# A change to a kernel

A Trainium2 kernel in raw Bass. Each change is traced through the code before it is run; then its result is given, and at the end why.

## The inputs

From the reference program:

~~~python
D_MODEL = 1024
BATCH = 1
SEQ = 512
DEPTH = 2
EPS = 1e-6
ROPE_THETA = 10000.0
NEG = -1e30
TINY = 1e-30
Q_BLOCK = 128
NSA_HEADS = 8
NSA_KV_GROUPS = 2
NSA_HEAD_DIM = 64
CMP_BLOCK = 32
CMP_STRIDE = 16
CMP_HIDDEN = 4 * NSA_HEAD_DIM
SLC_BLOCK = 64
SLC_TOPK = 16
N_LOCAL_FORCED = 2
FORCE_BONUS = 1e4
SLC_Q_BLOCK = 64
WINDOW = 512
MLA_HEADS = 8
MLA_Q_LORA = 256
MLA_KV_LORA = 128
MLA_NOPE = 64
MLA_ROPE = 32
MLA_V = 64
D_FF = 4 * D_MODEL
NSA_Q_COLS = NSA_HEADS * NSA_HEAD_DIM
NSA_KV_COLS = 2 * NSA_KV_GROUPS * NSA_HEAD_DIM
NSA_GATE_COLS = 3 * NSA_HEADS
IN_SPLITS = (NSA_Q_COLS, NSA_KV_COLS, NSA_KV_COLS, NSA_KV_COLS, NSA_GATE_COLS,
             MLA_Q_LORA, MLA_KV_LORA, MLA_ROPE, D_MODEL, D_MODEL)
IN_COLS = sum(IN_SPLITS)
kernel_name = 'hybrid_nsa_mla_gated_block'
_gather_bg = jax.vmap(jax.vmap(lambda t, i: t[i]))
_drawn_inputs = setup_inputs
def setup_inputs(seed: int = 0) -> dict:
    key = jax.random.key(seed)
    ks = jax.random.split(key, 20)
    L = DEPTH
    hd = NSA_HEAD_DIM
    def nrm(k, shape, scale):
        return jax.random.normal(k, shape, jnp.float32) * scale
    def gain(k, shape):
        return 1.0 + nrm(k, shape, 0.02)
    return {
        'x': nrm(ks[0], (BATCH, SEQ, D_MODEL), 1.0),
        'attn_norm': gain(ks[1], (L, D_MODEL)),
        'w_in': nrm(ks[2], (L, D_MODEL, IN_COLS), D_MODEL ** -0.5),
        'cmp_pe': nrm(ks[3], (L, 2, CMP_BLOCK, hd), 0.1),
        'cmp_w1': nrm(ks[4], (L, 2, CMP_BLOCK * hd, CMP_HIDDEN), (CMP_BLOCK * hd) ** -0.5),
        'cmp_w2': nrm(ks[5], (L, 2, CMP_HIDDEN, hd), CMP_HIDDEN ** -0.5),
        'nsa_w_o': nrm(ks[6], (L, NSA_Q_COLS, D_MODEL), NSA_Q_COLS ** -0.5),
        'mla_q_norm': gain(ks[7], (L, MLA_Q_LORA)),
        'mla_kv_norm': gain(ks[8], (L, MLA_KV_LORA)),
        'mla_w_uq': nrm(ks[9], (L, MLA_Q_LORA, MLA_HEADS * (MLA_NOPE + MLA_ROPE)), MLA_Q_LORA ** -0.5),
        'mla_w_ukv': nrm(ks[10], (L, MLA_KV_LORA, MLA_HEADS * (MLA_NOPE + MLA_V)), MLA_KV_LORA ** -0.5),
        'mla_w_o': nrm(ks[11], (L, MLA_HEADS * MLA_V, D_MODEL), (MLA_HEADS * MLA_V) ** -0.5),
        'w_out': nrm(ks[12], (L, D_MODEL, D_MODEL), D_MODEL ** -0.5),
        'mlp_norm': gain(ks[13], (L, D_MODEL)),
        'w_up': nrm(ks[14], (L, D_MODEL, D_FF), D_MODEL ** -0.5),
        'w_down': nrm(ks[15], (L, D_FF, D_MODEL), D_FF ** -0.5),
        'final_norm': gain(ks[16], (D_MODEL,)),
    }
def setup_inputs(seed=0):
    import zlib
    import numpy as np
    out = dict(_drawn_inputs(seed))
    spreads = {}
    factors = {'attn_norm': 8.0,
     'cmp_pe': 2.711,
     'mla_q_norm': 8.0,
     'mla_kv_norm': 8.0,
     'final_norm': 2.846}
    for name, (base, spread) in spreads.items():
        noise = np.random.default_rng([zlib.crc32(name.encode()), seed]).standard_normal(out[name].shape)
        drawn = base * np.exp(spread * noise) if base else spread * noise
        out[name] = jnp.asarray(drawn.astype(out[name].dtype))
    for name, factor in factors.items():
        out[name] = (out[name] * factor).astype(out[name].dtype)
    return out
~~~

## The kernel

This version passes the check below. Parts that the changes do not touch are left out, as marked.

~~~python
from contextlib import ExitStack
import concourse.bass as bass
from concourse import mybir
F32 = mybir.dt.float32
R32 = mybir.dt.float32r
BF16 = mybir.dt.bfloat16
ACT = mybir.ActivationFunctionType
ALU = mybir.AluOpType
AX = mybir.AxisListType
P = 128
L = 2
S = 512
# ... lines 13 to 136 left out
class Chain:
    def __init__(self, eng, sem):
        self.eng, self.sem, self.n = eng, sem, 0
    def restart(self):
        self.eng.sem_clear(self.sem)
        self.n = 0
    def mark(self, ins):
        ins.then_inc(self.sem, 1)
        self.n += 1
    def wait(self):
        self.eng.wait_ge(self.sem, self.n)
def build(nc, units, units_n, params, x_in, tables, cf32, cmasks, gates_dram, out):
    ctx = ExitStack()
    with ctx:
# ... lines 151 to 154 left out
        def sem(name):
            return ctx.enter_context(nc.semaphore(name))
# ... lines 157 to 169 left out
        on = sb("on", [P, 2, 3, S], R32)
        vblk = sb("vblk", [P, 2, 4, P], R32)
        F = sb("F", [P, 8, S], F32)
# ... lines 173 to 178 left out
        constb = sb("constb", [P, 3, P], BF16)
# ... lines 180 to 204 left out
        identb, causal = constb[:, 0, :], constb[:, 1, :]
        cmask = constb[:, 2, :].rearrange("p (q n) -> p q n", q=QT)
# ... lines 207 to 213 left out
        def sems(*names):
            return [sem(n) for n in names]
        eps = small[:, 0, 16:17]
        tbf = E[:, 3:5, :].rearrange("p a n -> p (a n)")
        half_out = [E[:, 4, :], E[:, 5, :], Y[:, 0, :], Y[:, 1, :], rs[:, :], kpe[:, :], E[:, 0, :], E[:, 1, :]]
        final = [F[:, 4, :], F[:, 5, :], F[:, 6, :], F[:, 7, :], F[:, 0, :], F[:, 1, :], Y[:, 0, :], Y[:, 1, :]]
        def wslot(u):
            return narrow[:, SN[u] % 2] if u in SN else wsplit[:, BN[u] % 2]
        def staged(u):
            return stage_n[:, SN[u] % 2, :] if u in SN else stage[:, BN[u] % 2, :]
        def split_begins(eng, l, u, f=0):
            if u in SN:
                eng.wait_ge(s_wn[SN[u] % 2], l * (8 * NS) + (SN[u] // 2 + 1) * 16)
            else:
                eng.wait_ge(s_w[BN[u] % 2], l * (8 * NB) + f * (16 * KT) + (BN[u] // 2 + 1) * 16)
            eng.wait_ge(s_wused, l * NU + f * U_QUARTER + (earlier(u) + 1 + WUSED0))
        def split_rounded(eng, l, u, f=0):
            if u in SN:
                eng.wait_ge(s_whin, l * NS + (SN[u] + 1))
            else:
                eng.wait_ge(s_whi, l * NB + f * U_QUARTER + (BN[u] + 1))
        def split_done(eng, l, u, f=0):
            if u in SN:
                eng.wait_ge(s_wlon[SN[u] % 2], l * (NS // 2) + (SN[u] // 2 + 1))
            else:
                eng.wait_ge(s_wlo[BN[u] % 2], l * (NB // 2) + f * KT + (BN[u] // 2 + 1))
        def g_tile(t):
            return PS[BANK[t]]
        def last_tile(n):
            return PS[LAST_BANKS[n % 4]]
        def b_tile(m):
            return (SB + TP)[m % 4]
        def pt_view(slot, c, qt):
            if qt < 3:
                t = PT[:, slot, c, 0:QT * PT_STEP].rearrange("p (k n) -> p k n", n=PT_STEP)
                return t[:, 0:qt + 1, qt * P:(qt + 1) * P]
            t = PT[:, slot, c, P:P + QT * PT_STEP].rearrange("p (k n) -> p k n", n=PT_STEP)
            return t[:, 0:QT, 2 * P:3 * P]
        def tp_view(i, qt):
            return TP[i][:, 0:(qt + 1) * P].rearrange("p (k n) -> p k n", n=P)
        def closes(j):
            t, e, br, qt = JOBS[j]
            if qt > 0 or (j < NSA_NJ and br == 0):
                return None
            return (0 if j < NSA_NJ else HEADS) + 2 * t + e
        def o_place(n, c):
            tile, half = n // 2, slice(64 * (n % 2), 64 * (n % 2) + 64)
            return on[half, c, tile, :] if tile < 3 else xg[half, c, tile, :]
        def prob(j, w):
            return F[:, PROB_ROWS[j % len(PROB_ROWS)], 0:w]
        s_const, s_init = sems("s_const", "s_init")
        s_params = sem("s_params")
        s_x = sems("s_x0", "s_x1", "s_x2", "s_x3")
        s_w = sems("s_w0", "s_w1")
        s_wn = sems("s_wn0", "s_wn1")
        s_whi, s_whin = sems("s_whi", "s_whin")
        s_wlon = sems("s_wlon0", "s_wlon1")
        s_wlo = sems("s_wlo0", "s_wlo1")
        s_wused = sem("s_wused")
        s_first = sem("s_first")
        s_gfree = sem("s_gfree")
        s_par = sem("s_par")
        s_sq, s_sqadd = sems("s_sq", "s_sqadd")
        s_eps = sem("s_eps")
        s_ms, s_rms, s_rec, s_diag, s_spread, s_rs = sems("s_ms", "s_rms", "s_rec", "s_diag", "s_spread", "s_rs")
        s_tab = sem("s_tab")
        s_xhi, s_xlo = sems("s_xhi", "s_xlo")
        s_cosd, s_rot, s_roped = sems("s_cosd", "s_rot", "s_roped")
        s_rhi, s_rlo, s_kl = sems("s_rhi", "s_rlo", "s_kl")
        s_vhi, s_vlo = sems("s_vhi", "s_vlo")
        s_cc, s_tb, s_tbhi, s_tblo = sems("s_cc", "s_tb", "s_tbhi", "s_tblo")
        s_tgT, s_tg, s_gt = sems("s_tgT", "s_tg", "s_gt")
        s_pe1, s_swap, s_kpe = sems("s_pe1", "s_swap", "s_kpe")
        s_csq, s_cms, s_crms, s_cdiag, s_cspread = sems("s_csq", "s_cms", "s_crms", "s_cdiag", "s_cspread")
        s_cf, s_chi, s_clo = sems("s_cf", "s_chi", "s_clo")
        s_ty = sem("s_ty")
        s_gst = sems("s_gst0", "s_gst1")
        s_ald = sems("s_ald0", "s_ald1")
        s_gld = sems("s_gld0", "s_gld1", "s_gld2", "s_gld3")
        s_hcp, s_hsum, s_ht, s_hs = sems("s_hcp", "s_hsum", "s_ht", "s_hs")
        s_hT, s_hThi = sems("s_hT", "s_hThi")
        s_kchi = sem("s_kchi")
        s_cs, s_cmax, s_cexp, s_cw = sems("s_cs", "s_cmax", "s_cexp", "s_cw")
        s_cT, s_cThi = sems("s_cT", "s_cThi")
        s_scores, s_max, s_exp, s_rsum, s_scl = sems("s_scores", "s_max", "s_exp", "s_rsum", "s_scl")
        s_trans, s_phi, s_plo = sems("s_trans", "s_phi", "s_plo")
        s_pv = sem("s_pv")
        s_ohi, s_ofree, s_olo = sems("s_ohi", "s_ofree", "s_olo")
        s_mready, s_mhi, s_mlo = sems("s_mready", "s_mhi", "s_mlo")
        s_mab, s_mg, s_mghi, s_mglo = sems("s_mab", "s_mg", "s_mghi", "s_mglo")
        s_hsq, s_hhi, s_hlo = sems("s_hsq", "s_hhi", "s_hlo")
        s_fin, s_out = sems("s_fin", "s_out")
        s_stand = sem("s_stand")
        s_carry = sem("s_carry")
        s_dvec = sem("s_dvec")
        block = ctx.enter_context(nc.Block())
        @block.sync
        def _(sp):
            def load(n, eng_slot):
                sp.dma_start(stage[:, eng_slot, :], units[bass.ds(n, 1)].rearrange("o p n -> (o p) n")).then_inc(s_w[eng_slot], 16)
            def load_narrow(n, slot):
                sp.dma_start(stage_n[:, slot, :], units_n[bass.ds(n, 1)].rearrange("o p n -> (o p) n")).then_inc(s_wn[slot], 16)
            for slot in range(2):
                if slot == 1:
                    sp.wait_ge(s_x[2], 16)
                sp.dma_start(stage[:, slot, :], units[slot]).then_inc(s_w[slot], 16)
            sp.wait_ge(s_x[3], 16)
            for slot in range(2):
                sp.dma_start(stage_n[:, slot, :], units_n[slot]).then_inc(s_wn[slot], 16)
            with sp.Fori(0, L) as l:
                for u in range(U_MLP):
                    if u == U_OUT:
                        sp.wait_ge(s_wused, l * NU + (U_OUT + WUSED0))
                        for slot in range(2):
                            load_narrow(l * NS + (NS + slot), slot)
                    if u in BN:
                        split_done(sp, l, u)
                        load(l * NB + (BN[u] + 2), BN[u] % 2)
                    elif SN[u] < NS - 2:
                        split_done(sp, l, u)
                        load_narrow(l * NS + (SN[u] + 2), SN[u] % 2)
                with sp.Fori(0, QUARTERS * KT) as i:
                    for y in range(2):
                        b = BN[U_MLP] + y
                        sp.wait_ge(s_wlo[b % 2], l * (NB // 2) + i + (b // 2 + 1))
                        load(l * NB + i * 2 + (b + 2), b % 2)
# ... lines 340 to 347 left out
        def _(pool):
            pool.dma_start(par_all[:, :], params).then_inc(s_params, 16)
            pool.memset(ones[:, :], 1.0).then_inc(s_init, 1)
            pool.memset(vblk[:, :, :, :].bitcast(F32), 0.0).then_inc(s_init, 1)
            pool.wait_ge(s_x[1], 16)
            pool.dma_start(constf[:, :, :], cf32).then_inc(s_const, 16)
            pool.dma_start(F[:, 4, 0:3 * P].rearrange("p (c n) -> p c n", c=3), cmasks).then_inc(s_const, 16)
            pool.dma_start(rope[:, :, :], tables).then_inc(s_const, 16)
            pool.wait_ge(s_const, 48)
            with pool.Fori(0, L) as l:
                def key_rest(br):
                    pool.wait_ge(s_rhi, l * 6 + (br + 1))
                    for gr in range(2):
                        src = F[64 * gr:64 * gr + 64, 4 + (br + 1) % 2, :]
# ... lines 362 to 380 left out
                def output_rest(n, scaled):
# ... lines 382 to 384 left out
                    pool.tensor_tensor(o_place(n, 1), F[half_, 5, :], F[half_, 4, :], ALU.add)\
# ... lines 386 to 436 left out
                def load_late_gate(m):
# ... lines 438 to 442 left out
                    pool.dma_start(F[:, m % 4, :], gates_dram[KT + m]).then_inc(s_gld[m % 4], 16)
                for m in range(4):
                    load_late_gate(m)
                for m in range(KT):
# ... lines 447 to 451 left out
                    pool.tensor_tensor(H[:, 1, m, :], F[:, 6 + m % 2, :], H[:, 0, m, :], ALU.subtract).then_inc(s_mglo, 1)
                with pool.Fori(0, QUARTERS) as f:
                    for m in range(KT):
# ... lines 455 to 457 left out
                        pool.tensor_tensor(F[:, m % 2, :], Y[:, m % 2, :], Y[:, m % 2, :], ALU.mult)\
                            .then_inc(s_hsq, 1)
        @block.scalar
        def _(act):
# ... lines 462 to 464 left out
            def square(n, m, x_ready, gain):
# ... lines 466 to 468 left out
                act.activation(F[:, m % 2 if m > 0 else 2, :], x[:, m, :], ACT.Square).then_inc(s_sq, 1)
# ... lines 470 to 478 left out
            act.wait_ge(s_eps, 1)
# ... lines 480 to 486 left out
            with act.Fori(0, L) as l:
                def emptied(t):
                    act.wait_ge(s_gfree, l * NG + (TILE[t] + 1 + GFREE0))
                def swap(r):
# ... lines 491 to 493 left out
                    for q in range(4):
                        o = q ^ 1
                        ins = act.activation(F[32 * q:32 * q + 32, r % 2, :], g_tile(ROPED[r])[32 * o:32 * o + 32, :], ACT.Copy)
                    ins.then_inc(s_rot, 1)
                def q_hi(t):
                    act.wait_ge(s_roped, l * 7 + (t + 4))
                    q = F[:, 4 + (t + 3) % 2, :]
                    act.activation(QS[0:64, 2 * t, :], q[0:64], ACT.Copy, scale=NSA_SCALE)
                    act.activation(QS[64:128, 2 * t + 1, :], q[64:128], ACT.Copy, scale=NSA_SCALE).then_inc(s_rhi, 1)
                def k_hi(br):
                    act.wait_ge(s_roped, l * 7 + (2 + br))
                    for gr in range(2):
                        k = F[64 * gr:64 * gr + 64, 4 + (br + 1) % 2, :]
# ... lines 507 to 517 left out
                def copies(kind):
                    if kind == 0:
                        act.wait_ge(s_roped, l * 7 + 1)
                        src = F[:, 4, :]
# ... lines 522 to 537 left out
                def swap_key():
                    act.wait_ge(s_pe1, l + 1)
                    act.activation(F[64:96, 6, :], kpe[96:128, :], ACT.Copy)
                    act.activation(F[96:128, 6, :], kpe[64:96, :], ACT.Copy).then_inc(s_swap, 1)
# ... lines 542 to 553 left out
                def hidden_copy(kind):
                    act.wait_ge(s_wused, l * NU + (UNIT["W1", 4 * kind + 3] + 1 + WUSED0))
                    act.activation(F[0:64, 6, 256 * kind:256 * kind + 256], O[kind][64:128, 0:256], ACT.Copy)\
                        .then_inc(s_hcp, 1)
                def hidden_tanh(kind):
                    cols = slice(256 * kind, 256 * kind + 256)
                    act.wait_ge(s_hsum, l * 2 + (kind + 1))
                    act.activation(F[0:64, 6, cols], F[0:64, 7, cols], ACT.Tanh, scale=0.5).then_inc(s_ht, 1)
# ... lines 562 to 570 left out
                        act.activation(dst, src, ACT.Copy, scale=0.5).then_inc(s_hThi, 1)
                def kc_hi():
                    act.wait_ge(s_wused, l * NU + (UNIT["W2K", 0] + 1 + WUSED0))
                    act.activation(kcmp[:, 0, :], g_tile(("W2K", 0))[:, 0:64], ACT.Copy).then_inc(s_kchi, 1)
                def vc_hi():
                    act.wait_ge(s_wused, l * NU + (UNIT["W2V", 0] + 1 + WUSED0))
                    for b in range(4):
                        rows = slice(32 * b, 32 * b + 32)
                        src = g_tile(("W2V", 0))[rows, 0:2 * HD].rearrange("p (g n) -> p g n", g=2)
                        ins = act.activation(vblk[rows, :, b, 0:HD], src, ACT.Copy)
                    ins.then_inc(s_kchi, 1)
                def compressed_exp(i):
                    act.wait_ge(s_kpe, l + 1)
                    act.wait_ge(s_cmax, l * 2 + (i + 1))
                    act.activation(E[:, 3 + i, :], F[:, 4 + i, :], ACT.Exp).then_inc(s_cexp, 1)
                def compressed_hi(gr):
                    act.wait_ge(s_cT, l * 2 + (gr + 1))
                    act.activation(pcT[:, gr, 0, :], g_tile(("WT", gr))[:, :], ACT.Copy).then_inc(s_cThi, 1)
                def probs_hi(j):
                    hp, qt = j // QT, JOBS[j][3]
                    act.wait_ge(s_trans, l * NJ + (j + 1))
                    if hp >= 2:
                        act.wait_ge(s_pv, l * NHP + (hp - 1))
                    act.activation(pt_view(hp % 2, 0, qt), tp_view(j % 2, qt), ACT.Copy).then_inc(s_phi, 1)
                def exps(i):
                    w = (JOBS[i][3] + 1) * P
                    act.wait_ge(s_max, l * NJ + (i + 1))
                    act.activation(prob(i, w), SB[i % 2][:, 0:w], ACT.Exp, bias=nmx[:, i % 4:i % 4 + 1],
                                   accum_out=sums[:, i % 4:i % 4 + 1]).then_inc(s_exp, 1)
                def output_hi(j, n):
                    half_ = slice(64 * (n % 2), 64 * (n % 2) + 64)
                    act.wait_ge(s_pv, l * NHP + (j // QT + 1))
                    if n >= 2:
                        act.wait_ge(s_olo, l * NHEAD + (n - 1))
                    if n == 6:
                        act.wait_ge(s_wused, l * NU + (UNIT["GATE", NGATE - 1] + 1 + WUSED0))
                    act.activation(F[half_, 4, :], O[n % 2][64:128, :], ACT.Copy)
                    act.activation(o_place(n, 0), O[n % 2][0:64, :], ACT.Copy).then_inc(s_ohi, 1)
                def gate_tanh(i):
                    emptied(("GATE", i))
                    act.activation(Y[:, i % 2, :], Y[:, i % 2, :], ACT.Tanh, scale=0.5).then_inc(s_ty, 1)
                def mla_begin(p):
                    act.wait_ge(s_scores, l * NJ + QK_AFTER[p])
                    if p < 2:
                        for e in range(2):
                            ins = act.activation(MK[64:128, p, e, 0, :], kpe[64:128, :], ACT.Copy)
                        ins.then_inc(s_mhi, 1)
                def mla_q(p, e):
                    emptied(("MQ", p, e))
                    act.activation(MQ[:, p % 2, e, 0, :], E[:, e, :], ACT.Copy).then_inc(s_mhi, 1)
                def mla_k(p):
                    act.wait_ge(s_mready, l * 12 + (3 * p + 3))
                    for e in range(2):
                        ins = act.activation(MK[0:64, p % 2, e, 0, :], g_tile(("MK", p, 0))[64 * e:64 * e + 64, :], ACT.Copy)
                    ins.then_inc(s_mhi, 1)
                def mla_v(p):
                    act.wait_ge(s_pv, l * NHP + V_AFTER[p])
                    act.wait_ge(s_wused, l * NU + (UNIT["MLA", p] + 1 + WUSED0))
                    src = g_tile(("MV", p, 0))[:, :].rearrange("p (a n) -> p a n", n=HD)
# ... lines 630 to 636 stand in the diff
                    if u in BN and item != ("GATE", FIRST_GATE - 1):
                        split_hi(l, BIG[BN[u] + 2])
                    if u == 0:
                        spread(l * 2)
                    if name == "VC":
                        copies(0)
                    if name == "KS":
                        blocks_hi(0)
                    if item == ("V", 0):
                        k_hi(0)
                        copies(1)
                    if name == "KW":
                        blocks_hi(1)
                    if item == ("V", 1):
                        v_hi()
                        k_hi(1)
                    if item == ("CQ", 0):
                        q_hi(0)
                    if item == ("CQ", 1):
                        q_hi(1)
                    if name == "CQ":
                        c_square(i)
                    if item == ("Q", 2):
                        c_root()
                    if name == "MISC":
                        q_hi(2)
                        swap_key()
                    if item == ("Q", 3):
                        nsa_gates()
                        hidden_copy(0)
                        hidden_tanh(0)
                    if item in ROPED:
                        swap(ROPED.index(item))
                    if item == ("GATE", 0):
                        hidden_hi(0)
                        split_hi(l, UNIT["W2K", 0])
                        q_hi(3)
                    if item == ("GATE", 2):
                        kc_hi()
                    if item == ("W1", 7):
                        hidden_copy(1)
                        hidden_tanh(1)
                    if name == "GATE":
                        gate_tanh(i)
                    for n in SMALL_AT.get(item, []):
                        split_hi(l, SMALL[n])
                act.wait_ge(s_cspread, l * 2 + 2)
                for i in range(STEPS):
                    if 0 <= i - LAG_SPLIT < NJ:
                        probs_hi(i - LAG_SPLIT)
                    if i < NJ:
                        exps(i)
                    if i == 0:
                        hidden_hi(1)
                    if i in (2, 4):
                        compressed_exp(i // 4)
                    if i == 3:
                        vc_hi()
# ... lines 695 to 715 left out
                    if 10 <= i < 13:
                        c_hi(i - 10)
                for m in range(KT):
                    if m % 2 == 1:
                        split_hi(l, U_WB + m // 2 + 2)
                    act.wait_ge(s_mg, l * KT + (m + 1))
                    act.activation(H[:, 0, m, :], F[:, 6 + m % 2, :], ACT.Copy).then_inc(s_mghi, 1)
                for m in range(KT):
                    split_hi(l, U_OUT + m + 2)
                    square(l * 2 + 1, m, l * NG + (G_OUT + m + 1 + GFREE0), par[:, PR_MLP + m:PR_MLP + m + 1])
                def up(f):
                    for m in range(KT):
                        if isinstance(f, int) and m == 0:
                            root(l * 2 + 1)
                        split_hi(l, U_MLP + m + 2, f)
                        if isinstance(f, int) and m == 0:
                            spread(l * 2 + 1)
                        act.wait_ge(s_gfree, l * NG + f * U_QUARTER + (G_MLP + m + 1 + GFREE0))
                        act.activation(H[:, 0, m, :], Y[:, m % 2, :], ACT.Square).then_inc(s_hhi, 1)
                up(0)
                with act.Fori(0, QUARTERS - 1) as f:
                    for m in range(KT):
                        split_hi(l, U_MLP + KT + m + 2, f)
                    up(f + 1)
                for m in range(KT):
                    if m < KT - 1:
                        split_hi(l, NU - KT + m + 2)
                    square(l * 2 + 2, m, (l + 1) * NG + (GFREE0 - KT + m + 1), nextgain[:, m:m + 1])
                split_hi(l, NU + 1)
            root(L * 2)
        @block.vector
        def _(dve):
            chain = Chain(dve, s_dvec)
            def split_lo(l, u, f=0):
                split_rounded(dve, l, u, f)
                dve.tensor_tensor(wslot(u)[:, 1, :], staged(u), wslot(u)[:, 0, :], ALU.subtract)\
                    .then_inc(s_wlon[SN[u] % 2] if u in SN else s_wlo[BN[u] % 2], 1)
            def rest(out_ap, full, scale, hi):
                return dve.scalar_tensor_tensor(out_ap, full, scale, hi, ALU.mult, ALU.subtract)
            def norm_sum(n, m, gain):
                dve.wait_ge(s_sq, n * KT + (m + 1))
                if m > 0:
                    if m > 1:
                        dve.wait_ge(s_sqadd, n * KT + m)
                    dve.tensor_tensor(F[:, 2, :], F[:, 2, :], F[:, m % 2, :], ALU.add).then_inc(s_sqadd, 2 if m == 1 else 1)
                dve.wait_ge(s_xhi, n * KT + (m + 1))
                rest(xg[:, 1, m, :], x[:, m, :], gain, xg[:, 0, m, :]).then_inc(s_xlo, 1)
            def norm_diagonals(n):
                dve.wait_ge(s_rms, n + 1)
                dve.reciprocal(rc[:, 0, :], rc[:, 1, :]).then_inc(s_rec, 1)
                dve.wait_ge(s_const, 48)
                dve.wait_ge(s_rec, n + 1)
                dve.tensor_tensor(F[:, 3, :].rearrange("p (q n) -> p q n", q=QT), ident.unsqueeze(1).broadcast_to([P, QT, P]),
                                  rc[:, 0, :].unsqueeze(2).broadcast_to([P, QT, P]), ALU.mult).then_inc(s_diag, 1)
            dve.sem_inc(s_gfree, GFREE0)
            dve.memset(eps, EPS).then_inc(s_eps, 1)
            dve.wait_ge(s_params, 16)
            split_lo(0, 0)
            for m in range(KT):
                norm_sum(0, m, par_all[:, PR_ATTN + m:PR_ATTN + m + 1])
            split_lo(0, 1)
            dve.wait_ge(s_const, 48)
            dve.tensor_copy(constb[:, :, :].rearrange("p c n -> p (c n)"), F[:, 4, 0:3 * P]).then_inc(s_init, 1)
            with dve.Fori(0, L) as l:
                def evac(tile, unit, dst):
                    dve.wait_ge(s_wused, l * NU + (UNIT[unit] + 1 + WUSED0))
                    dve.tensor_tensor(dst, g_tile(tile)[:, :], rs[:, :], ALU.mult).then_inc(s_gfree, 1)
                def own(item):
                    dve.wait_ge(s_gfree, l * NG + (TILE[item] + 1 + GFREE0))
                def q_lo(t):
                    dve.wait_ge(s_rhi, l * 6 + (t + 3))
                    q = F[:, 4 + (t + 3) % 2, :]
                    rest(QS[64:128, 2 * t, :], q[0:64], NSA_SCALE, QS[0:64, 2 * t, :])
                    rest(QS[0:64, 2 * t + 1, :], q[64:128], NSA_SCALE, QS[64:128, 2 * t + 1, :]).then_inc(s_rlo, 1)
                def cosines(r):
                    dve.wait_ge(s_wused, l * NU + (UNIT[ROPED[r]] + 1 + WUSED0))
                    dve.wait_ge(s_tab, l + 1)
                    if r >= 2:
                        dve.wait_ge(s_roped, l * 7 + (r - 1))
                    dve.tensor_tensor(F[:, 2 + r % 2, :], g_tile(ROPED[r])[:, :], cosR, ALU.mult).then_inc(s_cosd, 1)
                def rotated(r):
                    dve.wait_ge(s_rot, l * 7 + (r + 1))
                    dve.tensor_tensor(F[:, r % 2, :], F[:, r % 2, :], sinR, ALU.mult).then_inc(s_gfree, 1)
                    if r == 2:
                        dve.wait_ge(s_cc, l * 2 + 1)
                    if r in (3, 4):
                        dve.wait_ge(s_kl, l * 2 + (r - 2))
                    if r in (5, 6):
                        dve.wait_ge(s_rlo, l * 4 + (r - 4))
                    own(ROPED[r])
                    dve.tensor_tensor(F[:, 4 + r % 2, :], F[:, 2 + r % 2, :], F[:, r % 2, :], ALU.add).then_inc(s_roped, 1)
                def v_lo():
                    dve.wait_ge(s_vhi, l + 1)
                    for tt in range(QT):
                        src = SB[tt // 2][:, 256 * (tt % 2):256 * (tt % 2) + 256].rearrange("p (a n) -> p a n", n=HD)
                        both = VN[:, tt, :, :, :].rearrange("p b g n -> p (b g) n")
                        ins = rest(both[:, :, HD:P], src, rc[:, 0, tt:tt + 1], both[:, :, 0:HD])
                    ins.then_inc(s_vlo, 1)
                def blocks(kind):
                    dve.wait_ge(s_cc, l * 2 + (kind + 1))
                    if kind == 1:
                        dve.wait_ge(s_tblo, l * 2 + 1)
                    tb = tbf.rearrange("p (j g n) -> p j g n", j=16, g=2)
                    dve.memset(tb[:, :, :, N_CMP:NC], 0.0)
                    tok = E[:, 1:3, :].rearrange("p g (n r) -> p r g n", r=16)[:, 0:16:2]
                    for hf in range(2):
                        pe = par[:, PR_PE + 16 * kind + 8 * hf:PR_PE + 16 * kind + 8 * hf + 8]
                        pe = pe.unsqueeze(2).unsqueeze(3).broadcast_to([P, 8, 2, N_CMP])
                        ins = dve.tensor_tensor(tb[:, 8 * hf:8 * hf + 8, :, 0:N_CMP], tok[:, :, :, hf:hf + N_CMP], pe,
                                                ALU.add)
                    ins.then_inc(s_tb, 1)
                def blocks_lo(kind):
                    dve.wait_ge(s_tbhi, l * 2 + (kind + 1))
                    dve.tensor_tensor(TB[:, kind, :, 1, :], tbf.rearrange("p (j n) -> p j n", j=16), TB[:, kind, :, 0, :],
                                      ALU.subtract)\
                        .then_inc(s_tblo, 1)
                def key_products():
                    own(("MISC", 0))
                    dve.tensor_tensor(kpe[64:128, :], E[64:128, 5, :], tabM[64:128, :], ALU.mult).then_inc(s_pe1, 1)
                def key_sum():
                    dve.wait_ge(s_swap, l + 1)
                    dve.tensor_tensor(kpe[64:128, :], kpe[64:128, :], F[64:128, 6, :], ALU.add).then_inc(s_kpe, 1)
                def nsa_gates():
                    dve.wait_ge(s_tg, l + 1)
                    dve.tensor_scalar(gt[:, :, :], gt[:, :, :], 0.5, 0.5, ALU.mult, ALU.add).then_inc(s_gfree, 1)
# ... lines 841 to 861 left out
                def hidden_sum(kind):
                    cols = slice(256 * kind, 256 * kind + 256)
                    dve.wait_ge(s_hcp, l * 2 + (kind + 1))
                    dve.tensor_tensor(F[0:64, 7, cols], O[kind][0:64, 0:256], F[0:64, 6, cols], ALU.add).then_inc(s_hsum, 1)
                def hidden(kind):
                    cols = slice(256 * kind, 256 * kind + 256)
                    dve.wait_ge(s_ht, l * 2 + (kind + 1))
                    dve.scalar_tensor_tensor(F[0:64, 7, cols], F[0:64, 6, cols], 1.0, F[0:64, 7, cols], ALU.add, ALU.mult)\
# ... lines 870 to 893 left out
                def compressed_max(i):
# ... lines 895 to 899 left out
                    ins = dve.tensor_tensor(F[:, 4 + i, :].rearrange("p (a n) -> p a n", n=NC), sc,
# ... lines 901 to 944 left out
                def output_lo(n):
                    half_ = slice(64 * (n % 2), 64 * (n % 2) + 64)
                    dve.wait_ge(s_ohi, l * NHEAD + (n + 1))
                    dve.tensor_tensor(F[half_, 5, :], O[n % 2][0:64, :], o_place(n, 0), ALU.subtract)\
# ... lines 949 to 1089 left out
                for m in range(KT):
# ... lines 1091 to 1095 left out
                    dve.scalar_tensor_tensor(F[:, 4 + m % 2, :], F[:, m % 4, :], 1.0, b_tile(m)[:, :], ALU.add, ALU.mult)\
# ... lines 1097 to 1103 left out
                    dve.tensor_tensor(F[:, 6 + m % 2, :], F[:, 4 + m % 2, :], half_out[m], ALU.add).then_inc(s_mg, 1)
# ... lines 1105 to 1110 left out
                def up(f):
                    for m in range(KT):
# ... lines 1113 to 1123 left out
                        dve.tensor_tensor(H[:, 1, m, :], F[:, m % 2, :], H[:, 0, m, :], ALU.subtract).then_inc(s_hlo, 1)
# ... lines 1125 to 1144 left out
        def _(pe):
# ... lines 1146 to 1159 left out
            def mean_square(n):
                pe.wait_ge(s_sqadd, n * KT + KT)
                for tt in range(QT):
                    ins = pe.matmul(SB[1][:, tt:tt + 1], F[:, 2, tt * P:(tt + 1) * P], ones[:, 0:1], start=True, stop=True)
                ins.then_inc(s_ms, 1)
            def spread(n):
                pe.wait_ge(s_diag, n + 1)
                pe.matmul(SB[0][:, :], ones[:, :], F[:, 3, :], start=True, stop=True).then_inc(s_spread, 1)
            pe.sem_inc(s_wused, WUSED0)
            with pe.Fori(0, L) as l:
# ... lines 1170 to 1181 left out
                    unit(u)
                    for tt in range(QT):
                        dst = SB[tt // 2][:, 256 * (tt % 2):256 * (tt % 2) + 256]
                        for k in range(4):
                            a, b = rows(xg, 4 * hf + k), wtile(u, k, 256)
                            cols = slice(tt * P, (tt + 1) * P)
                            pe.matmul(dst, a(0)[:, cols], b(0), start=hf == 0 and k == 0 and tt % 2 == 0, stop=False,
                                      skip_group_check=True)
                            pe.matmul(dst, a(0)[:, cols], b(1), start=False, stop=False, skip_group_check=True)
                            ins = pe.matmul(dst, a(1)[:, cols], b(0), start=False, stop=hf == 1 and k == 3,
                                            skip_group_check=True)
                    ins.then_inc(s_wused, 1)
                def gates_T():
                    free(("GT", 0))
                    pe.wait_ge(s_pe1, l + 1)
                    pe.sem_inc(s_carry, 1)
                    for tt in range(QT):
                        ins = pe.transpose(g_tile(("GT", 0))[:, 24 * tt:24 * tt + 24], E[0:24, 5, tt * P:(tt + 1) * P],
                                           ident[0:24, 0:24])
                    ins.then_inc(s_tgT, 1)
                def hidden(i):
                    kind, u = i // 4, UNIT["W1", i]
                    if i % 4 == 0:
                        pe.wait_ge(s_tblo, l * 2 + (kind + 1))
                    unit(u)
                    for c in range(4):
                        j = 4 * (i % 4) + c
                        for b in range(2):
                            ins = pe.matmul(O[kind][:, 0:256], TB[:, kind, j, :, :].rearrange("p c n -> p (c n)"), wtile(u, c, 256)(b),
                                            start=j == 0 and b == 0, stop=j == 15 and b == 1)
                    ins.then_inc(s_wused, 1)
                def hidden_T(kind):
                    free(("HT", kind))
                    pe.wait_ge(s_hs, l * 2 + (kind + 1))
                    pe.sem_inc(s_carry, 1)
                    for c in range(2):
                        ins = pe.transpose(g_tile(("HT", kind))[:, 64 * c:64 * c + 64],
                                           F[0:64, 7, 256 * kind + P * c:256 * kind + P * c + P], ident[0:64, 0:64])
                    ins.then_inc(s_hT, 1)
                def compressed_keys():
                    unit(UNIT["W2K", 0])
                    free(("W2K", 0))
                    emptied(("HT", 0))
                    for c in range(2):
                        ins = three(g_tile(("W2K", 0))[:, 0:64], wtile(UNIT["W2K", 0], c), lambda b: HK[:, b, c, :],
                                    c == 0, c == 1)
                    ins.then_inc(s_wused, 1)
                def compressed_values():
                    unit(UNIT["W2V", 0])
                    free(("W2V", 0))
                    emptied(("HT", 1))
                    for gr in range(2):
                        for c in range(2):
                            ins = three(g_tile(("W2V", 0))[:, 64 * gr:64 * gr + 64], lambda b: HV[:, b, c, gr, :],
                                        wtile(UNIT["W2V", 0], c, 64), c == 0, c == 1)
                    ins.then_inc(s_wused, 1)
                def compressed_scores(i, piece):
                    dst, q2 = g_tile(("CS", i)), piece // 4
                    qt = 2 * i + q2
                    if piece == 0:
                        free(("CS", i))
                        emptied(("W2K", 0))
                        pe.wait_ge(s_rlo, l * 4 + 4)
                    for h in (2 * (piece % 4), 2 * (piece % 4) + 1):
                        for c in range(2):
                            pe.matmul(dst[:, q2 * 256 + h * NC:q2 * 256 + (h + 1) * NC],
                                      QS[:, h, qt * P:(qt + 1) * P], kcmp[:, c, (h // 4) * NC:(h // 4 + 1) * NC],
                                      start=(piece == 0 and h == 0 and c == 0), stop=False, skip_group_check=True)
                    if piece % 4 == 3:
                        ins = pe.matmul(dst[:, q2 * 256:(q2 + 1) * 256], identb,
                                        cmask[:, qt, :].unsqueeze(1).broadcast_to([P, HEADS, NC]),
                                        start=False, stop=(q2 == 1), skip_group_check=True)
                    if piece == 7:
                        ins.then_inc(s_cs, 1)
                def weights_T(gr):
                    free(("WT", gr))
                    pe.wait_ge(s_cw, l * 2 + 2)
                    for qt in range(QT):
                        cols = (qt % 2) * 256 + gr * P
                        ins = pe.transpose(g_tile(("WT", gr))[:, qt * P:(qt + 1) * P], E[:, 3 + qt // 2, cols:cols + P],
                                           ident)
                    ins.then_inc(s_cT, 1)
                def c_mean_squares():
                    free(("CM", 0))
                    pe.wait_ge(s_csq, l * 3 + 3)
                    for kind, tiles in enumerate(((0, 1), (2,))):
                        for tt in range(QT):
                            for c in tiles:
                                ins = pe.matmul(g_tile(("CM", 0))[:, QT * kind + tt:QT * kind + tt + 1],
                                                csq[:, c, tt * P:(tt + 1) * P], ones[:, 0:1], start=c == tiles[0],
                                                stop=c == tiles[-1])
                    ins.then_inc(s_cms, 1)
                def c_spread(kind):
                    free(("CB", kind))
                    pe.wait_ge(s_cdiag, l + 1)
                    pe.matmul(g_tile(("CB", kind))[:, :], ones[:, :], csq[:, kind, :], start=True, stop=True)\
                        .then_inc(s_cspread, 1)
                def gate(i, piece):
                    u, dst = UNIT["GATE", i], g_tile(("GATE", i))[:, :]
                    if piece == 0:
                        unit(u)
                        free(("GATE", i))
                    for k in (2 * piece, 2 * piece + 1):
                        ins = three(dst, wtile(u, k), rows(xg, k), k == 0, k == KT - 1)
                    if piece == PIECES - 1:
                        ins.then_inc(s_wused, 1)
                def mla(p, piece):
                    u = UNIT["MLA", p]
                    if piece == 0:
                        pe.wait_ge(s_clo, l * 3 + 3)
                        unit(u)
                    free(tile_of(("MLA", p), piece))
                    dst = g_tile(tile_of(("MLA", p), piece))
                    if piece < 2:
                        for k in range(2):
                            ins = three(dst[:, :], wtile(u, 2 * k + piece), rows(cn, k), k == 0, k == 1)
                        ins.then_inc(s_mready, 1)
                    elif piece == 2:
                        three(dst[:, :], wtile(u, 4), rows(cn, 2), True, True).then_inc(s_mready, 1)
                    else:
                        for tt in range(QT):
                            ins = three(dst[:, tt * P:(tt + 1) * P], lambda c: cn[:, c, 2, tt * P:(tt + 1) * P],
                                        wtile(u, 5), True, True)
                        ins.then_inc(s_wused, 1)
                def gate_ahead(i):
                    project(("GATE", i), (lambda k: compressed_scores(i - 3, k)) if i in (3, 4) else None)
                for item in PREFIX:
                    name, i = item
                    if name == "V":
                        pe.wait_ge(s_rs, l * 2 + 1)
                        values_of(i)
                    elif name == "W1":
                        hidden(i)
                    elif name == "W2K":
                        compressed_keys()
                    elif name == "W2V":
                        continue
                    elif name == "GATE":
# ... lines 1320 to 1326 stand in the diff
                        project(item, lambda k: spread(l * 2) if k == 5 else None)
                    else:
                        project(item)
                    if item == ("Q", 2):
                        c_mean_squares()
                    if item == ("MISC", 0):
                        c_spread(0)
                        c_spread(1)
                    if item == ("W1", 3):
                        gates_T()
                    if item == ("GATE", 0):
                        hidden_T(0)
                def scores(i):
                    t, e, br, qt = JOBS[i]
                    w = (qt + 1) * P
                    dst = SB[i % 2]
                    if i >= 2:
                        pe.wait_ge(s_exp, l * NJ + (i - 1))
                    if i < NSA_NJ:
                        for c in range(2):
                            pe.matmul(dst[:, 0:w], QS[:, 2 * t + e, qt * P:w], KN[:, br, t // 2, c, 0:w],
                                      start=(c == 0), stop=False)
                    else:
                        if qt == QT - 1:
                            pe.wait_ge(s_mlo, l * NMLO + (MLO["MQ", t, e] + 1))
                            emptied(("MK", t, 0))
                        three(dst[:, 0:w], lambda c: MQ[:, t % 2, e, c, qt * P:w], lambda c: MK[:, t % 2, e, c, 0:w],
                              True, False)
                    pe.matmul(dst[:, qt * P:w], identb, causal, start=False, stop=True).then_inc(s_scores, 1)
                def turn(j):
                    pe.wait_ge(s_scl, l * NJ + (j + 1))
                    if j >= 2:
                        pe.wait_ge(s_plo, l * NJ + (j - 1))
                    else:
                        pe.wait_ge(s_gfree, l * NG + (LAST_T[j] + 1 + GFREE0))
                    for kt in range(JOBS[j][3] + 1):
                        ins = pe.transpose(TP[j % 2][:, kt * P:(kt + 1) * P], prob(j, S)[:, kt * P:(kt + 1) * P], ident)
                    ins.then_inc(s_trans, 1)
                def values(j):
                    t, e, br, kt = JOBS[j]
                    nsa, slot = j < NSA_NJ, (j // QT) % 2
                    n = (0 if nsa else HEADS) + 2 * t + e
                    dst = O[n % 2]
                    opens = kt == QT - 1 and br == 0
                    pe.wait_ge(s_plo, l * NJ + (j + 1))
                    if opens and n == 1:
                        emptied(("WT", 1))
                    if opens and n >= 2:
                        pe.wait_ge(s_ofree, l * NHEAD + (n - 1))
                    if opens and not nsa and e == 0:
                        emptied(("MV", t, 0))
                    if nsa and br == 1 and kt == 0:
                        gr, b = t // 2, 2 * (t % 2) + e
                        emptied(("WT", gr))
                        for c in range(2):
                            pe.matmul(dst[:, :], vblk[:, gr, b, :], pcT[:, gr, c, :], start=False, stop=False,
                                      skip_group_check=True)
                    v = VN[:, kt, br, t // 2, :] if nsa else MV[t % 2][:, kt, e, :]
                    for c in range(2):
# ... lines 1386 to 1588 left out
~~~

## The check

Each version is built for the chip and then run in the instruction-level simulator with its race detector on. The run must end, and the outputs must be finite and agree with the reference within bounds. A version can fail by a data race, a semaphore race, a deadlock, NaN or inf, wrong values, a read of memory that it has not written, or a refusal by the build. The simulator fills memory that was never written with NaN and refuses most reads of bytes that still belong to an earlier tile. The race detector takes semaphore waits and drains, with what follows from them, as order. Queue order serves between TensorE's matmuls and transposes, except in the row-tile case below; on another engine it does not order a compute instruction's write after an earlier compute instruction's read, whatever the distance. It also counts as data races, when nothing orders them, two engines on one PSUM bank and 32-partition quadrant, reads included; two matmuls from different row tiles of one tiling mode into one bank and quadrant; and two Pool instructions in which different Q7 cores both read or both write the same 16 partitions, the cores being counted from each operand's start partition. A wait on an engine's compute instruction covers its earlier compute instructions. Most reads of SBUF or PSUM bytes last written under another tensor's name are refused, padding included.

## Change 1, to the kernel above

~~~diff
--- before.py
+++ after.py
@@ -630,7 +630,7 @@
                     act.activation(MV[p % 2][:, :, :, 0:HD].rearrange("p t e n -> p (t e) n"), src, ACT.Copy)\
                         .then_inc(s_mhi, 1)
                 act.wait_ge(s_par, l + 1)
-                act.wait_ge(s_init, 3)
+                act.wait_ge(s_init, 2)
                 root(l * 2)
                 for u, item in enumerate(PREFIX):
                     name, i = item
@@ -1320,7 +1320,7 @@
                         gate_ahead(i)
                     elif name == "KC":
                         project(item, lambda k: pe.wait_ge(s_xlo, l * 16 + (k + 1)))
-                        pe.wait_ge(s_init, 3)
+                        pe.wait_ge(s_init, 2)
                         pe.wait_ge(s_const, 48)
                         mean_square(l * 2)
                     elif name == "VC":
~~~

### Trace

1. Hunks, in the diff's order.
 - Hunk 1, ScalarE, top of `act.Fori(0, L)`: `act.wait_ge(s_init, 3)` becomes 2, just before `root(l * 2)`.
 - Hunk 2, TensorE, the "KC" branch of `PREFIX`: `pe.wait_ge(s_init, 3)` becomes 2, ahead of `pe.wait_ge(s_const, 48)` and `mean_square(l * 2)`.
 - No buffer, shape, bank or index changes. Semaphore `s_init` is touched, with the data behind it: `ones`, `vblk`, `constb`, and `F[:, 4, 0:3 * P]`, which the `constb` copy reads.

2. Increments of `s_init` in the printed lines:
 - a: `pool.memset(ones[:, :], 1.0).then_inc(s_init, 1)`
 - b: `pool.memset(vblk[:, :, :, :].bitcast(F32), 0.0).then_inc(s_init, 1)`
 - c: `dve.tensor_copy(constb...).then_inc(s_init, 1)`

 The total is 3, reached once before the loops, with no printed clear. The old threshold needed all of a, b and c. The new one needs any two. Pool's increments come as a, then b, so the pairs to consider are {a, b} and {a, c}; {b, c} cannot occur without a.

3. Can c arrive before b? VectorE reaches c after `s_params` at 16, the eight `norm_sum(0, m, ...)` and `dve.wait_ge(s_const, 48)`. `s_params` comes from a DMA issued before both memsets, so it says nothing of b. `norm_sum` waits on `s_sq` and `s_xhi`, which are ScalarE increments, and on VectorE's own `s_sqadd`. The ScalarE preamble is partly left out; the printed part has `s_eps`, a VectorE increment. No printed link leads from those to memset b.

4. Does `s_const` at 48 carry b? Its three DMAs stand after b in Pool's program, behind `pool.wait_ge(s_x[1], 16)`. That wait is on an input DMA, not on the memset. A DMA start is issue order after b. The Trainium skill's "PSUM — Partial Sum Buffer" page warns that the sequencer waits only for earlier instructions to be dispatched, not completed. Its GPSIMD page says that completion gates what waits on the instruction's semaphore and does not hold back the next Pool instruction. A completed constant DMA therefore does not prove that the large `vblk` memset (2·4·128 = 1024 fp32 per partition) is complete. Nothing in the printed lines waits on b before those DMAs.

5. Trip l = 0 at the changed waits. Order a, b: `s_init` is 2 and TensorE's wait passes with c still open. Order a, c: `s_init` is also 2 and the wait passes with b still open. In practice b probably lands early, yet b and c belong to different engines with no semaphore between them. The value 2 does not name which of them was met. At l = 1 the count is still 3 or on the way there, and both waits pass.

6. Is `constb` itself exposed? Its first printed TensorE read is in `compressed_scores`, through `identb` and `cmask`, and later in `scores` through `causal`. Before it, `spread(l * 2)` waits on `s_diag`, a VectorE increment from `norm_diagonals`. Its call for l = 0 is left out, but it is not among the preamble lines printed before c, so it falls later in VectorE's program. A wait on that instruction covers c. The `constb` read thus looks ordered by another path, and a data race there is not established.

7. Is `F[:, 4, :]` overwritten while c reads it? `rotated(0)` writes `F[:, 4 + r % 2, :]` after `dve.wait_ge(s_rot, ...)`. `swap(0)` feeds that from ScalarE, downstream of the roped tile's projection. `PREFIX` order is left out, so whether `s_diag` has passed by then is not fully shown. VectorE's own `dve.wait_ge(s_rec, n + 1)` in `norm_diagonals` follows c and covers it when that call comes first. This suspicion remains open but secondary.

8. `ones` and `vblk`. `mean_square(0)` reads `ones`: both pairs contain a, so that read is covered. `vc_hi` writes `vblk[rows, :, b, 0:HD]` after the memset. In the pair {a, c} the changed wait does not cover b, but many Pool results of the loop, such as key rests, precede attention and cover Pool's earlier instructions. A `vblk` race is possible rather than certain.

9. Weighing. The data read later seems mostly held by later waits. The first fault is at TensorE's changed wait: threshold 2 over increments from Pool and VectorE, where b and c are unordered. That ambiguity does not depend on the timing of the run and is met before any `constb` or `vblk` use. The remaining chance of passing lies in the checker treating the constant DMAs as following memset b. The forecast is a semaphore race on `s_init`.

Verdict before the run: it fails with a semaphore race (chance of passing: 14 in 100).

### Result

The version failed with a semaphore race.

~~~text
SemaphoreRace: PE (I-5828) waits for semaphore $101 s_init >= 2, which can be met by Pool (I-669) (incremented it to 1), Pool (I-670) (incremented it to 2) and also by Pool (I-669) (incremented it to 1), DVE (I-3670) (incremented it to 3): on hardware the wait may pass after either.
~~~

## Trying a fix

Step 5 found it, and step 9 weighed it: the message's PE wait is hunk 2's, Pool I-669 and I-670 are memsets a and b, DVE I-3670 is copy c. The copy is to be ordered after both memsets.

~~~diff
--- before.py
+++ after.py
@@ -776,4 +776,5 @@
             split_lo(0, 1)
             dve.wait_ge(s_const, 48)
+            dve.wait_ge(s_init, 2)
             dve.tensor_copy(constb[:, :, :].rearrange("p c n -> p (c n)"), F[:, 4, 0:3 * P]).then_inc(s_init, 1)
             with dve.Fori(0, L) as l:
~~~

The copy's increment now follows both memset increments, so every wait for 2 counts exactly those two. Pool issues the memsets before any wait, so no deadlock is expected. Readers of `constb` no longer wait for the copy through `s_init`; `s_diag` likely covers them before `compressed_scores`, and `s_rec` likely covers the reuse of `F[:, 4, :]`. A left-out early reader is the main remaining risk. Chance of passing: 90 in 100.

The patched version passed the check.

The run confirms that ordering the copy behind both memsets clears the race at TensorE's lowered wait; the patched version was not run on a chip. The patch cures the fault and keeps both thresholds of 2. It gives up any overlap of VectorE's copy with the `vblk` memset. That `s_diag` and `s_rec` cover `constb` and `F[:, 4, :]` is a guess at left-out lines, marked likely; the run reported nothing against it.

## Why change 1 failed

The rule, that different increments must not be able to meet one wait, comes from the message; the check only lists a semaphore race among the faults. Before the change the threshold 3 required all three increments, so their order did not matter.

Whether a chip would give wrong numbers is unclear. `ones` is covered by either pair. `constb` is likely covered by `spread`'s wait on `s_diag`, though the `norm_diagonals` call in the loop is left out. In the failing version the order of `vblk` rests on later Pool waits, partly left out.

The trace in hindsight. Steps 2 and 3 decided it, and both hold: two of three increments suffice, and nothing printed orders the `vblk` memset against VectorE's copy. The message names only PE.

Step 3 leaned on a partly left-out ScalarE preamble, and steps 6 and 7 on the left-out `norm_diagonals` call and `PREFIX` order. The result bears out step 4 and settles the doubt left in step 9: the checker did not take the constant DMAs as order after the `vblk` memset. The doubts of steps 6 and 7 about `constb` and `F[:, 4, :]` are not touched by the repair, and the patched version passed in the simulator. Step 8's `vblk` doubt is gone there, since 2 now always includes that memset.

To carry over. When a wait's threshold on a semaphore shared by several engines is lowered, list every increment and check that only one set of them can reach the new value; otherwise the increment that no longer counts can be ordered after the wait or after the counted increments, or be given a semaphore of its own, and its data must still be ordered before it is read.
